# A change to a kernel

A Trainium2 kernel in Tile. Each change is traced through the code before it is run; then its result is given, and at the end why.

## The inputs

From the reference program:

~~~python
D_MODEL = 1024
BATCH = 1
SEQ = 2048
DEPTH = 1
DEC_BATCH = 8
DEC_SEQ = 1
PAST_LEN = 2048
PAGE_SIZE = 128
N_HEADS = 8
N_KV_HEADS = 2
HEAD_DIM = 64
GROUP = N_HEADS // N_KV_HEADS
ATTN_W = N_HEADS * HEAD_DIM
KV_W = N_KV_HEADS * HEAD_DIM
CONV_CH = D_MODEL - ATTN_W
MIX_W = ATTN_W + CONV_CH
IN_W = ATTN_W + 2 * KV_W + 2 * CONV_CH
CONV_WIDTH = 31
WINDOW = 128
BLOCK = 128
N_BUCKETS = 32
MAX_DISTANCE = WINDOW
N_META = 16
D_FF = 4 * D_MODEL
EPS = 1e-6
kernel_name = "hymba_swa_sink_conformer_conv_decoder_step"
_drawn_inputs = setup_inputs
def setup_inputs(seed: int = 0) -> dict:
    key = jax.random.key(seed)
    ks = jax.random.split(key, 20)
    f = jnp.float32
    nrm = lambda k, shape, sc: jax.random.normal(k, shape, f) * sc
    return {
        'x_prompt': nrm(ks[0], (BATCH, SEQ, D_MODEL), 1.0),
        'x_sample': nrm(ks[1], (DEC_BATCH, DEC_SEQ, D_MODEL), 1.0),
        'cache_k': nrm(ks[2], (DEPTH, DEC_BATCH, WINDOW, N_KV_HEADS, HEAD_DIM), 1.0),
        'cache_v': nrm(ks[3], (DEPTH, DEC_BATCH, WINDOW, N_KV_HEADS, HEAD_DIM), 1.0),
        'state_conv': nrm(ks[4], (DEPTH, DEC_BATCH, CONV_WIDTH - 1, CONV_CH), 0.5),
        'meta_tokens': nrm(ks[5], (N_META, D_MODEL), 1.0),
        'rel_bias': nrm(ks[6], (N_BUCKETS, N_HEADS), 0.5),
        'norm1_g': 1.0 + nrm(ks[7], (DEPTH, D_MODEL), 0.02),
        'w_in': nrm(ks[8], (DEPTH, D_MODEL, IN_W), D_MODEL ** -0.5),
        'attn_sinks': nrm(ks[9], (DEPTH, N_HEADS), 0.5),
        'conv_w': nrm(ks[10], (DEPTH, CONV_WIDTH, CONV_CH), CONV_WIDTH ** -0.5),
        'conv_b': nrm(ks[11], (DEPTH, CONV_CH), 0.02),
        'conv_ln_g': 1.0 + nrm(ks[12], (DEPTH, CONV_CH), 0.02),
        'conv_ln_b': nrm(ks[13], (DEPTH, CONV_CH), 0.02),
        'w_out': nrm(ks[14], (DEPTH, MIX_W, D_MODEL), MIX_W ** -0.5),
        'norm2_g': 1.0 + nrm(ks[15], (DEPTH, D_MODEL), 0.02),
        'w_up': nrm(ks[16], (DEPTH, D_MODEL, D_FF), D_MODEL ** -0.5),
        'w_down': nrm(ks[17], (DEPTH, D_FF, D_MODEL), D_FF ** -0.5),
        'norm_f_g': 1.0 + nrm(ks[18], (D_MODEL,), 0.02),
    }
def setup_inputs(seed=0):
    import zlib
    import numpy as np
    out = dict(_drawn_inputs(seed))
    spreads = {}
    factors = {'norm1_g': 2.726,
     'attn_sinks': 23.185,
     'conv_b': 3.195,
     'conv_ln_g': 15.09,
     'conv_ln_b': 39.698,
     'norm2_g': 9.615,
     'norm_f_g': 25.254}
    for name, (base, spread) in spreads.items():
        noise = np.random.default_rng([zlib.crc32(name.encode()), seed]).standard_normal(out[name].shape)
        drawn = base * np.exp(spread * noise) if base else spread * noise
        out[name] = __import__('jax').numpy.asarray(drawn.astype(out[name].dtype))
    for name, factor in factors.items():
        out[name] = (out[name] * factor).astype(out[name].dtype)
    return out
~~~

## The kernel

This version passes the check below. Parts that the changes do not touch are left out, as marked.

~~~python
from contextlib import ExitStack
import concourse.bass as bass
import concourse.tile as tile
from concourse import mybir
from concourse.masks import make_identity
F32 = mybir.dt.float32
F32R = mybir.dt.float32r
AF = mybir.ActivationFunctionType
ALU = mybir.AluOpType
PSUM = bass.MemoryType.PSUM
D = 1024
SEQ = 2048
NMETA = 16
NSMP = 8
HD = 64
NH = 8
WIN = 128
CW = 31
EPS = 1e-6
NEG = -1.0e30
PT = [384, 448, 448, 448, 320]
BQ = [128, 112, 112, 112, 80]
NT = len(PT)
RT = [PT[i] + (NSMP if i == NT - 1 else 0) for i in range(NT)]
TI = [RT[i] + (NMETA if i == 0 else 0) for i in range(NT)]
OFF = [TI[i] - RT[i] for i in range(NT)]
XO = [8 * sum(TI[:i]) for i in range(NT)]
YO = [8 * sum(RT[:i]) for i in range(NT)]
TM = max(TI)
TS = max(TM, CW - 1 + TI[0])
EW = 384
S_IN, S_OUT, S_FF = 0, 14, 22
NSLAB_W = 86
G1, G2, GF, CWT, CB, LG, LB, SK, SKR = 0, 8, 16, 24, 148, 152, 156, 160, 168
NSMALL = 169
HR = [slice(0, HD), slice(HD, 2 * HD)]
STEP = "step"
class Background:
    def __init__(self, clock):
        self.clock = clock
        self.gens = []
    def add(self, gen, first=False):
        if first:
            self.gens.insert(0, gen)
        else:
            self.gens.append(gen)
        return gen
    def step(self, budget):
        t0 = self.clock[0]
        for g in list(self.gens):
            while True:
                if self.clock[0] - t0 >= budget:
                    return
                try:
                    r = next(g)
                except StopIteration:
                    self.gens.remove(g)
                    break
                if r is STEP:
                    break
    def drain(self, gens=None):
        while any(g in self.gens for g in gens) if gens is not None else self.gens:
            self.step(DRAIN)
def trunk(tc, x_in, w_all, smalls, rel, ck, cv, sconv, y_out, kv_out, ck_out, cv_out, up_out, us_out):
    nc = tc.nc
    with ExitStack() as ctx:
        cp = ctx.enter_context(tc.tile_pool(name="cp", bufs=1))
        tp = ctx.enter_context(tc.tile_pool(name="tp", bufs=NSLOT))
        tm = ctx.enter_context(tc.tile_pool(name="tm", bufs=NTMP))
        sl = ctx.enter_context(tc.tile_pool(name="sl", bufs=3))
        at = ctx.enter_context(tc.tile_pool(name="at", bufs=1))
        dr = ctx.enter_context(tc.tile_pool(name="dr", bufs=1, space=bass.MemoryType.DRAM))
        pm = ctx.enter_context(tc.tile_pool(name="pm", bufs=3, space=PSUM))
        pa = ctx.enter_context(tc.tile_pool(name="pa", bufs=2, space=PSUM))
        p1 = ctx.enter_context(tc.tile_pool(name="p1", bufs=1, space=PSUM))
        def ahead(gen, off, cond=None):
            while True:
                try:
                    if off and (cond is None or cond()):
                        with tc.high_priority(off):
                            r = next(gen)
                    else:
                        r = next(gen)
                except StopIteration:
                    return
                yield r
        clock = [0.0]
        def dcost(ap, extra=0.0):
            n = 1
            for s in ap.shape[1:]:
                n *= s
            clock[0] += n / 960.0 + 0.07 + extra
        def tt(out, a, b, op):
            dcost(out)
            return nc.vector.tensor_tensor(out, a, b, op=op)
        def stt(out, a, s, b, op0, op1):
            dcost(out, 0.06)
            return nc.vector.scalar_tensor_tensor(out, a, s, b, op0=op0, op1=op1)
        def ts(out, a, s1, s2, op0, op1=None):
            dcost(out)
            if op1 is None:
                return nc.vector.tensor_scalar(out, a, s1, None, op0=op0)
            return nc.vector.tensor_scalar(out, a, s1, s2, op0=op0, op1=op1)
        def recip(out, a):
            dcost(out)
            clock[0] += out.shape[-1] * 0.0054
            return nc.vector.reciprocal(out, a)
        def act(out, a, f, bias=0.0, scale=1.0, accum_out=None):
            if accum_out is None:
                return nc.scalar.activation(out, a, f, bias=bias, scale=scale)
            return nc.scalar.activation(out, a, f, bias=bias, scale=scale, accum_out=accum_out)
        def cpy(out, a):
            return nc.scalar.copy(out, a)
        def f(ap):
            return ap.bitcast(F32)
        def slot(dt=F32):
            t = tp.tile([128, TS], dt, tag="t", name="t")
            return t
        def tmp(dt=F32):
            t = tm.tile([128, TM], dt, tag="m", name="m")
            return t
        def misc(main=False):
            if main:
                t = pm.tile([128, 512], F32, tag="mm", name="mx")
            else:
                t = p1.tile([128, 512], F32, tag="st", name="st")
            return t
        def mm(out, lhsT, rhs, start, stop):
            return nc.tensor.matmul(out, lhsT, rhs, start=start, stop=stop)
        sm = cp.tile([128, NSMALL], F32, name="sm")
        nc.scalar.dma_start(sm, smalls)
        relt = tp.tile([128, TM], F32, tag="t", name="relt")
        nc.gpsimd.dma_start(relt[:33, :8 + EW], rel)
        idn = cp.tile([128, 128], F32, name="idn")
        make_identity(nc, idn)
        ones = cp.tile([128, 128], F32, name="ones")
        nc.vector.memset(ones, 1.0)
        epst = cp.tile([128, 1], F32, name="epst")
        nc.vector.memset(epst, EPS)
        sq0 = cp.tile([128, 1], F32, name="sq0")
        act(sq0, epst, AF.Sqrt)
        bias = cp.tile([128, NH, 256], F32, name="bias")
        scr = dr.tile([NSMP, NH, EW], F32, name="scr")
# ... lines 144 to 147 left out
        def dma_slab():
            k = pos["dma"]
            if k >= len(order):
                return
            r = sl.tile([128, 8, 128], F32, tag="raw", name="raw", bufs=NRAW)
            nc.sync.dma_start(r, w_all[order[k]].rearrange("p (k m) -> p k m", k=8))
            raws[k] = r
            pos["dma"] += 1
        def split_slab():
# ... lines 157 to 162 left out
            hi = sl.tile([128, 8, 128], F32R, tag="whi", name="whi", bufs=NSPL)
            lo = sl.tile([128, 8, 128], F32R, tag="wlo", name="wlo", bufs=NSPL)
# ... lines 165 to 169 left out
        def flush():
            while pend:
                pend.pop(0)()
        bg = Background(clock)
        cur = [0]
        def pe_step(hi, lo, n, evac, budget, late=False, parts=1, keep=False):
            k = cur[0]
            if not keep:
                cur[0] += 1
            while pos["split"] <= min(k + LA, len(order) - 1):
                split_slab()
            while pos["dma"] < min(k + LA + 1 + NRAW, len(order)):
                dma_slab()
            if late:
                flush()
            wh, wl = split[k] if keep else split.pop(k)
            ps = pm.tile([128, 512], F32, tag="mm", name="mm")
            o = ps[:, :n]
            seq = []
            if late:
                for c in range(8):
                    seq += [(wh, hi, c), (wh, lo, c), (wl, hi, c)]
            else:
                for c in range(8):
                    seq += [(wh, hi, c), (wh, lo, c)]
                seq += [(wl, hi, c) for c in range(8)]
            cut = [len(seq) * (p + 1) // parts for p in range(parts)]
            for j, (w, a, c) in enumerate(seq):
                mm(o, w[:, c, :], a[c], j == 0, j == len(seq) - 1)
                if j + 1 == cut[0]:
                    old = list(pend)
                    pend.clear()
                    for e in old:
                        e()
                if j + 1 in cut:
                    bg.step(budget / parts)
            pend.append(lambda: evac(ps))
        onesr = cp.tile([128, 128], F32R, name="onesr")
        nc.vector.tensor_copy(onesr, ones)
        def colsum(a, n, main=False):
            hi = tmp(F32R)
            lo = tmp(F32R)
            cpy(hi[:, :n], a[:, :n])
            tt(lo[:, :n], a[:, :n], f(hi[:, :n]), ALU.subtract)
            ps = misc(main)
            mm(ps[:, :n], onesr, hi[:, :n], True, False)
            mm(ps[:, :n], onesr, lo[:, :n], False, True)
            return ps
        def rstd(a, n, scale, quick, main=False):
            if not quick:
# ... lines 220 to 223 left out
                rs = tm.tile([128, TM], F32, tag="rs", name="rs", bufs=2)
# ... lines 225 to 232 left out
            r = at.tile([128, 4], F32, tag="rq", name="rq", bufs=2)
# ... lines 234 to 246 left out
            rs = tm.tile([128, TM], F32, tag="rs", name="rs", bufs=2)
            cpy(rs[:, :n], ps[:, :n])
            yield rs
        def norm_stats(chunks, n, ready=None, quick=False):
            ssum = None
            prev = None
            for c in range(8):
# ... lines 254 to 260 left out
                elif c == 1:
                    ssum = tm.tile([128, TM], F32, tag="ss", name="ss", bufs=2)
# ... lines 263 to 267 left out
        def run_stats(gen, box):
            for r in gen:
                if r is None or r is STEP:
                    yield r
                else:
                    box.append(r)
# ... lines 274 to 278 left out
            def fin(p):
                c, h = p
                tt(lo[c][:, :n], h[:, :n], f(hi[c][:, :n]), ALU.subtract)
# ... lines 282 to 293 left out
        st = [dict() for _ in range(NT)]
        def load_x(i):
            ch = []
            for c in range(8):
                t = slot()
                q = nc.gpsimd if i == 1 else nc.sync
                q.dma_start(t[:, :TI[i]], x_in[:, XO[i] + c * TI[i]:XO[i] + (c + 1) * TI[i]])
                ch.append(t)
            return ch
        def norm1_gen(i):
            x = st[i]["x"] = load_x(i)
            yield STEP
            st[i]["h1h"], st[i]["h1l"] = [], []
            yield from norm_split(x, TI[i], G1, st[i]["h1h"], st[i]["h1l"], quick="a%d" % i in QUICK)
        def norm1_first():
            s = st[0]
            n = TI[0]
            dma_slab()
# ... lines 312 to 317 left out
            for c in range(8):
                hi = slot(F32R)
                lo = slot(F32R)
                act(hi[:, :n], x[c][:, :n], AF.Copy, scale=sm[:, G1 + c:G1 + c + 1])
                stt(lo[:, :n], x[c][:, :n], sm[:, G1 + c:G1 + c + 1], f(hi[:, :n]), ALU.mult, ALU.subtract)
                s["h1h"].append(hi)
                s["h1l"].append(lo)
            split_slab()
            box = []
            for _ in run_stats(norm_stats(x, n, quick="a0" in QUICK), box):
                pass
            s["rs"] = slot()
            cpy(s["rs"][:, :n], box[0][:, :n])
            return g1
        def win_alloc(i):
            n = TI[i]
            s = st[i]
            if i == 0:
                k0 = slot(F32R)
                k1 = slot(F32R)
                l0 = slot(F32R)
                l1 = slot(F32R)
                vt = slot()
                s["kh"], s["kl"], s["vt"], s["ko"] = [k0[:, :n], k1[:, :n]], [l0[:, :n], l1[:, :n]], vt[:, :n], 0
                s["u"] = []
                for c in range(4):
                    t = slot()
                    nc.vector.memset(t[:, :CW - 1], 0.0)
                    s["u"].append(t[:, :CW - 1 + n])
            else:
                kk = at.tile([128, 4, 128 + TM], F32R, tag="kk", name="kk")
                vt = at.tile([128, 128 + TM], F32, tag="vt", name="vt")
                s["kh"], s["kl"], s["vt"], s["ko"] = [kk[:, 0], kk[:, 1]], [kk[:, 2], kk[:, 3]], vt[:, :], 128
                s["kk"] = kk
                u = at.tile([128, 4, CW - 1 + TM], F32, tag="u", name="u")
                s["u"] = [u[:, c, :] for c in range(4)]
            s["q"] = {}
        def win_evac(i, m):
            n = TI[i]
            ev = win_evac_scaled(i, m)
            if i > 0:
                return ev
            def ev0(ps):
                t = tmp()
                tt(t[:, :n], ps[:, :n], st[0]["rs"][:, :n], ALU.mult)
                ev(t)
            return ev0
        def win_evac_scaled(i, m):
            n = TI[i]
            s = st[i]
            last = i == NT - 1
            if m < 8:
                c = m // 2
                if m % 2 == 0:
                    def ev(ps):
                        sg = tmp()
                        act(sg[:, :n], ps[:, :n], AF.Sigmoid)
                        s["sg"] = sg
                else:
                    def ev(ps):
                        u = s["u"][c]
                        if i > 0:
                            cpy(u[:, :CW - 1], st[i - 1]["uh"][:, c, :])
                        tt(u[:, CW - 1:CW - 1 + n], ps[:, :n], s["sg"][:, :n], ALU.mult)
                        if "uh" not in s:
                            uh = at.tile([128, 4, CW - 1], F32, tag="uh", name="uh", bufs=2)
                            s["uh"] = uh
                        e = CW - 1 + OFF[i] + PT[i]
                        cpy(s["uh"][:, c, :], u[:, e - (CW - 1):e])
                        s.setdefault("udone", []).append(c)
                        if c == 3 and last:
                            nc.gpsimd.dma_start(up_out, s["uh"])
            elif m == 8:
                def ev(ps):
                    o = s["ko"]
                    if i > 0:
                        p = st[i - 1]["khist"]
                        cpy(s["kk"][:, :, :128], f(p))
                    for kv in range(2):
# ... lines 397 to 404 left out
                    if last:
                        e0 = OFF[i] + PT[i]
                        kvo = at.tile([128, 2, 128 + NSMP], F32, tag="kvo", name="kvo")
                        s["kvo"] = kvo
                        cpy(kvo[:, 0, :], ps[:, e0 - 128:e0 + NSMP])
                    else:
                        kn = at.tile([128, 4, 128], F32R, tag="khist", name="khist")
# ... lines 412 to 419 left out
            elif m == 9:
                def ev(ps):
                    o = s["ko"]
                    if i > 0:
                        cpy(s["vt"][:, :128], st[i - 1]["vhist"])
                    cpy(s["vt"][:, o:o + n], ps[:, :n])
                    e = o + OFF[i] + PT[i]
                    if last:
                        cpy(s["kvo"][:, 1, :], s["vt"][:, e - 128:e + NSMP])
                        nc.gpsimd.dma_start(kv_out, s["kvo"])
                    else:
                        vn = at.tile([128, 128], F32, tag="vhist", name="vhist")
                        cpy(vn, s["vt"][:, e - 128:e])
                        s["vhist"] = vn
            else:
                def ev(ps):
                    c = m - 10
                    for kv in range(2):
                        hr, xr = HR[kv], HR[1 - kv]
                        q = slot(F32R)
                        s["q"][kv * 4 + c] = q
                        act(q[hr, :n], ps[hr, :n], AF.Copy, scale=HD ** -0.5)
                        stt(q[xr, :n], ps[hr, :n], HD ** -0.5, f(q[hr, :n]), ALU.mult, ALU.subtract)
                    if last:
                        if c == 0:
                            qs = at.tile([128, NSMP, NH], F32, tag="qs", name="qs")
# ... lines 446 to 448 left out
                        for kv in range(2):
                            r = HR[kv]
                            act(s["qs"][r, :, kv * 4 + c], ps[r, e:e + NSMP], AF.Copy, scale=HD ** -0.5)
            return ev
        def win_step(i, m, budget, keep=False):
            n = TI[i]
            s = st[i]
            if "q" not in s:
                win_alloc(i)
            pe_step([t[:, :n] for t in s["h1h"]], [t[:, :n] for t in s["h1l"]], n, win_evac(i, m), budget,
                    parts=PARTS1 if i < 2 else 1, keep=keep)
        def cat_alloc(i):
            ch = at.tile([128, 4, TM], F32R, tag="cah", name="cah")
            cl = at.tile([128, 4, TM], F32R, tag="cal", name="cal")
            st[i]["cah"], st[i]["cal"] = ch, cl
        def attn_gen(i, blocks):
            s = st[i]
            bq = BQ[i]
            for b in blocks:
# ... lines 468 to 473 left out
                vps = misc()
                nc.tensor.transpose(vps[:na, 0:128], s["vt"][:, k0:kc], idn)
                nc.tensor.transpose(vps[:bq, 128:256], s["vt"][:, kc:kc + bq], idn)
                if i > 0 or NS0 == 1:
                    yield STEP
                vv = at.tile([128, 2, 4, HD], F32R, tag="vv", name="vv", bufs=2)
# ... lines 480 to 484 left out
                for kv in range(2):
                    hr, xr = HR[kv], HR[1 - kv]
                    sp = []
                    for c in range(4):
                        if c % 2 == 0:
                            t = pa.tile([128, 2, 256], F32, tag="s", name="s")
                            sp.append(t)
                        o = sp[-1][:bq, c % 2, :nk]
                        q = s["q"][kv * 4 + c]
                        mm(o, q[:, qc:qc + bq], s["kh"][kv][:, k0:k0 + nk], True, False)
                        mm(o, q[:, qc:qc + bq], s["kl"][kv][:, k0:k0 + nk], False, True)
                    if i > 0 or NS0 == 1:
                        yield STEP
                    p = at.tile([128, 4, 256], F32, tag="p", name="p", bufs=NPB)
                    mx = at.tile([128, 4], F32, tag="mx", name="mx", bufs=2)
                    nm = at.tile([128, 4], F32, tag="nm", name="nm", bufs=2)
                    es = at.tile([128, 4], F32, tag="es", name="es", bufs=2)
                    dn = at.tile([128, 4], F32, tag="dn", name="dn", bufs=2)
                    rd = at.tile([128, 4], F32, tag="rd", name="rd", bufs=2)
                    b0 = 128 - na
                    for c in range(4):
                        h = kv * 4 + c
                        dcost(p[:, c, :nk], 0.06)
                        nc.vector.tensor_tensor_reduce(
                            out=p[:bq, c, :nk], in0=sp[c // 2][:bq, c % 2, :nk], in1=bias[:bq, h, b0:b0 + nk],
                            scale=1.0, scalar=sm[:bq, SK + h:SK + h + 1], op0=ALU.add, op1=ALU.max,
                            accum_out=mx[:bq, c:c + 1])
                    ts(nm[:bq], mx[:bq], -1.0, None, ALU.mult)
                    tt(es[:bq], sm[:bq, SK + kv * 4:SK + kv * 4 + 4], mx[:bq], ALU.subtract)
                    act(es[:bq], es[:bq], AF.Exp)
                    for c in range(4):
                        act(p[:bq, c, :nk], p[:bq, c, :nk], AF.Exp, bias=nm[:bq, c:c + 1], accum_out=dn[:bq, c:c + 1])
                    yield STEP
                    tt(dn[:bq], dn[:bq], es[:bq], ALU.add)
                    recip(rd[:bq], dn[:bq])
                    for c in range(4):
                        act(p[:bq, c, :nk], p[:bq, c, :nk], AF.Copy, scale=rd[:bq, c:c + 1])
                    yield STEP
                    pp = []
                    for j, (a, r) in enumerate(((0, na), (na, bq))):
                        t = pa.tile([128, 512], F32, tag="pt", name="pt")
                        for c in range(4):
                            nc.tensor.transpose(t[:r, c * bq:(c + 1) * bq], p[:bq, c, a:a + r], idn[:bq, :bq])
                        pp.append(t)
                    if i > 0 or NS0 == 1:
                        yield STEP
                    pts = []
                    for j, r in ((0, na), (1, bq)):
                        ph = at.tile([128, 512], F32R, tag=f"ph{j}", name=f"ph{j}")
                        pl = at.tile([128, 512], F32R, tag=f"pl{j}", name=f"pl{j}")
                        cpy(ph[:r, :4 * bq], pp[j][:r, :4 * bq])
                        pts.append((ph, pl, r))
                    for j, r in ((0, na), (1, bq)):
                        tt(pts[j][1][:r, :4 * bq], pp[j][:r, :4 * bq], f(pts[j][0][:r, :4 * bq]), ALU.subtract)
                    if i > 0 or NS0 == 1:
                        yield STEP
                    ot = misc()
                    o = ot[:, :4 * bq]
                    for j, (ph, pl, r) in enumerate(pts):
                        w = vv[:r, j, 2 * kv:2 * kv + 2, :].rearrange("p k d -> p (k d)")
                        mm(o, w, ph[:r, :4 * bq], j == 0, False)
                        mm(o, w, pl[:r, :4 * bq], False, j == 1)
                    if i > 0 or NS0 == 1:
                        yield STEP
                    od = p[hr, :, :bq]
# ... lines 550 to 556 left out
        def sample_gen(i):
            s = st[i]
            e = OFF[i] + PT[i]
            qs = s["qs"]
            kvo = s["kvo"]
            nq = NSMP * NH
            sbias = at.tile([nq, 129], F32, tag="sbias", name="sbias")
            a = scr[:]
            nc.gpsimd.dma_start(sbias, bass.AP(tensor=a.tensor, offset=a.offset + 127, ap=[[EW, nq], [1, 129]]))
            scs = misc()
            def cache(src, b):
                t = at.tile([128, 128], F32, tag="ckb", name="ckb", bufs=2)
                nc.gpsimd.dma_start(t, src[:, b * 128:(b + 1) * 128])
                return t
            kbs = [cache(ck, 0), cache(ck, 1)]
            for b in range(NSMP):
                yield STEP
                kb = kbs.pop(0)
                if 0 < b < NSMP - 1:
                    kbs.append(cache(ck, b + 1))
                mm(scs[:, b * NH:(b + 1) * NH], kb, qs[:, b, :], True, True)
                nc.gpsimd.dma_start(ck_out[:, b * 128:(b + 1) * 128], kb)
                yield
            yield STEP
            sct = at.tile([128, nq], F32, tag="sct", name="sct")
            cpy(sct, scs[:, :nq])
            yield STEP
            ps = misc()
            nc.tensor.transpose(ps[:nq, :128], sct, idn)
            yield STEP
            srow = at.tile([nq, 129], F32, tag="srow", name="srow")
            cpy(srow[:, :128], ps[:nq, :128])
            yield STEP
            ps = misc()
            mm(ps[:nq, :NSMP], qs.rearrange("p b h -> p (b h)"), kvo[:, 0, 128:128 + NSMP], True, True)
            yield STEP
            dm = at.tile([nq, NSMP], F32, tag="dm", name="dm")
            nc.gpsimd.memset(dm, 1.0)
            nc.gpsimd.affine_select(out=dm, in_=dm, pattern=[[-NH, NSMP]], compare_op=ALU.is_ge, fill=0.0,
                                    base=0, channel_multiplier=1)
            nc.gpsimd.affine_select(out=dm, in_=dm, pattern=[[NH, NSMP]], compare_op=ALU.is_ge, fill=0.0,
                                    base=NH - 1, channel_multiplier=-1)
            yield STEP
            sself = at.tile([nq, NSMP], F32, tag="sself", name="sself")
            tt(sself, ps[:nq, :NSMP], dm, ALU.mult)
            nc.vector.tensor_reduce(srow[:, 128:129], sself, op=ALU.add, axis=mybir.AxisListType.X)
            mx = at.tile([nq, 4], F32, tag="smx", name="smx")
            tt(srow, srow, sbias, ALU.add)
            nc.vector.tensor_reduce(mx[:, 0:1], srow, op=ALU.max, axis=mybir.AxisListType.X)
            tt(mx[:, 0:1], mx[:, 0:1], sm[:nq, SKR:SKR + 1], ALU.max)
            ts(mx[:, 1:2], mx[:, 0:1], -1.0, None, ALU.mult)
            yield
            act(mx[:, 2:3], sm[:nq, SKR:SKR + 1], AF.Exp, bias=mx[:, 1:2])
            act(srow, srow, AF.Exp, bias=mx[:, 1:2], accum_out=mx[:, 3:4])
            yield STEP
            tt(mx[:, 3:4], mx[:, 3:4], mx[:, 2:3], ALU.add)
            recip(mx[:, 3:4], mx[:, 3:4])
            ts(srow, srow, mx[:, 3:4], None, ALU.mult)
            ts(sself, dm, srow[:, 128:129], None, ALU.mult)
            yield STEP
            ps = misc()
            nc.tensor.transpose(ps[:, 0:nq], srow[:, :128], idn[:nq, :nq])
            nc.tensor.transpose(ps[:NSMP, nq:2 * nq], sself, idn[:nq, :nq])
            nc.tensor.transpose(ps[:NSMP, 2 * nq:2 * nq + 128], kvo[:, 1, 128:128 + NSMP], idn)
            yield STEP
            pT = at.tile([128, nq], F32, tag="spT", name="spT")
            pS = at.tile([NSMP, nq + 128], F32, tag="spS", name="spS")
            cpy(pT, ps[:, 0:nq])
            cpy(pS, ps[:NSMP, nq:2 * nq + 128])
            yield STEP
            po = misc()
            vbs = [cache(cv, 0), cache(cv, 1)]
            for b in range(NSMP):
                yield STEP
                vb = vbs.pop(0)
                if 0 < b < NSMP - 1:
                    vbs.append(cache(cv, b + 1))
                mm(po[:, b * NH:(b + 1) * NH], vb, pT[:, b * NH:(b + 1) * NH], True, True)
                nc.gpsimd.dma_start(cv_out[:, b * 128:(b + 1) * 128], vb)
                yield
            mm(po[:, nq:2 * nq], pS[:, nq:nq + 128], pS[:, 0:nq], True, True)
            yield STEP
            oc = at.tile([128, nq], F32, tag="soc", name="soc")
            cpy(oc, po[:, 0:nq])
            tt(oc, po[:, nq:2 * nq], oc, ALU.add)
            yield
            for kv in range(2):
                hr = HR[kv]
                ov = oc[hr].rearrange("p (b k c) -> p k c b", b=NSMP, k=2)[:, kv]
                ch = s["cah"][hr, :, e:e + NSMP]
                cpy(ch, ov)
                tt(s["cal"][hr, :, e:e + NSMP], ov, f(ch), ALU.subtract)
            yield
        def conv_gen(i):
            s = st[i]
            n = PT[i]
            r = RT[i]
            o = OFF[i]
            cvs = s["cvs"] = {}
            pre = [slot() for _ in range(4)] if i == 0 else None
            s["pre"] = pre
            todo = [c for c in range(4) if i > 0 or c not in CPE]
            groups = [todo[j:j + CG] for j in range(0, len(todo), CG)]
            def taps(c, a):
                u = s["u"][c]
                wc = CWT + c * CW
                while c not in s.get("udone", []):
                    yield STEP
                ts(a[:, :n], u[:, o:o + n], sm[:, wc:wc + 1], sm[:, CB + c:CB + c + 1], ALU.mult, ALU.add)
                yield
                for k in range(1, CW):
                    stt(a[:, :n], u[:, o + k:o + k + n], sm[:, wc + k:wc + k + 1], a[:, :n], ALU.mult, ALU.add)
                    yield
            acc = {}
            for gr in groups:
                live = []
                for c in gr:
                    acc[c] = pre[c] if pre else slot()
                    live.append(taps(c, acc[c]))
                while live:
                    stuck = True
                    for g in list(live):
                        rv = next(g, 0)
                        if rv == 0:
                            live.remove(g)
                            stuck = False
                        elif rv is None:
                            stuck = False
                            yield
                    if stuck and live:
                        yield STEP
            for c in todo:
                a = acc[c]
                u = s["u"][c]
                wc = CWT + c * CW
                if i == NT - 1:
                    sct = tmp()
                    sc = sct[:, :NSMP * CW].rearrange("p (b k) -> p b k", b=NSMP)
                    nc.gpsimd.dma_start(sc[:, :, :CW - 1], sconv[:, c])
                    cpy(sc[:, :, CW - 1], u[:, CW - 1 + o + n:CW - 1 + o + n + NSMP])
                    nc.gpsimd.dma_start(us_out[:, c], sc)
                    prt = tmp()
                    pr = prt[:, :NSMP * CW].rearrange("p (b k) -> p b k", b=NSMP)
                    wv = sm[:, wc:wc + CW].unsqueeze(1).broadcast_to([128, NSMP, CW])
                    tt(pr, sc, wv, ALU.mult)
                    nc.vector.tensor_reduce(a[:, n:r], pr, op=ALU.add, axis=mybir.AxisListType.X)
                    ts(a[:, n:r], a[:, n:r], sm[:, CB + c:CB + c + 1], None, ALU.add)
                    yield
                cvs[c] = a
            while len(cvs) < 4:
                yield STEP
            s["ln"] = True
            su = tmp()
            tt(su[:, :r], cvs[0][:, :r], cvs[1][:, :r], ALU.add)
# ... lines 711 to 715 left out
            if "m%d" % i in QUICK:
                ps = misc(i < LNM)
                mm(ps[:, :r], ones, su[:, :r], True, True)
            else:
                ps = colsum(su, r, i < LNM)
            yield STEP
            for c in range(4):
                stt(cvs[c][:, :r], ps[:, :r], -1.0 / 512, cvs[c][:, :r], ALU.mult, ALU.add)
                yield
            ssum = tm.tile([128, TM], F32, tag="ss", name="ss", bufs=2)
            prev = None
            for c in range(4):
                sq = tmp()
                act(sq[:, :r], cvs[c][:, :r], AF.Square)
                if c == 0:
                    prev = sq
                elif c == 1:
                    tt(ssum[:, :r], prev[:, :r], sq[:, :r], ALU.add)
                else:
                    tt(ssum[:, :r], ssum[:, :r], sq[:, :r], ALU.add)
                yield
            yield STEP
            box = []
            yield from run_stats(rstd(ssum, r, 1.0 / 512, "l%d" % i in QUICK, i < LNM), box)
            rs = box[0]
            yield
            s["cvh"], s["cvl"] = [], []
            for c in range(4):
                t = cvs[c]
                sg = tmp()
                b = sm[:, LB + c:LB + c + 1]
                stt(t[:, :r], t[:, :r], sm[:, LG + c:LG + c + 1], rs[:, :r], ALU.mult, ALU.mult)
                act(sg[:, :r], t[:, :r], AF.Sigmoid, bias=b)
                stt(t[:, :r], t[:, :r], b, sg[:, :r], ALU.add, ALU.mult)
                yield
            while s.get("adone", 0) < PT[i] // BQ[i]:
                yield STEP
            for c in range(4):
                t = cvs[c]
                hi = slot(F32R)
                lo = slot(F32R)
                cpy(hi[:, :r], t[:, :r])
                s["cvh"].append(hi)
                s["cvl"].append(lo)
                yield
            for c in range(4):
                tt(s["cvl"][c][:, :r], cvs[c][:, :r], f(s["cvh"][c][:, :r]), ALU.subtract)
                yield
        def conv_pe_gen(i):
            s = st[i]
            n = RT[i]
            o = OFF[i]
            while "cvs" not in s:
                yield STEP
            dgs = [slot(), slot()]
            for c in CPE:
                while c not in s.get("udone", []):
                    yield STEP
                u = s["u"][c]
                ps = pm.tile([128, 512], F32, tag="mm", name="cps")
                for k in range(CW):
                    j = CWT + c * CW + k
                    dg = dgs[k // 3 % 2][:, k % 3 * 128:k % 3 * 128 + 128]
                    act(dg, idn, AF.Copy, scale=sm[:, j:j + 1])
                    mm(ps[:, :n], dg, u[:, o + k:o + k + n], k == 0, k == CW - 1)
                    if k % PEK == PEK - 1:
                        yield STEP
                yield STEP
                a = s["pre"][c]
                act(a[:, :n], ps[:, :n], AF.Identity, bias=sm[:, CB + c:CB + c + 1])
                s["cvs"][c] = a
                yield STEP
        def wout_step(i, m, budget):
            s = st[i]
            n = RT[i]
            hi = [s["cah"][:, c, :n] for c in range(4)] + [t[:, :n] for t in s["cvh"]]
            lo = [s["cal"][:, c, :n] for c in range(4)] + [t[:, :n] for t in s["cvl"]]
            if m == 0:
                s["x2"] = []
            xr = slot()
            c0 = XO[i] + m * TI[i] + OFF[i]
            nc.sync.dma_start(xr[:, :n], x_in[:, c0:c0 + n])
            def ev(ps):
                tt(xr[:, :n], ps[:, :n], xr[:, :n], ALU.add)
                s["x2"].append(xr)
            pe_step(hi, lo, n, ev, budget)
        def norm2_gen(i):
            s = st[i]
            s["h2h"], s["h2l"] = [], []
            while "x2" not in s:
                yield STEP
            yield from norm_split(s["x2"], RT[i], G2, s["h2h"], s["h2l"], ready=lambda c: len(s["x2"]) > c,
                                  quick="b%d" % i in QUICK)
        def up_step(i, fc, budget):
            s = st[i]
            n = RT[i]
            if fc % 8 == 0:
                s["hh"], s["hl"] = [], []
            def ev(ps):
                r = tmp()
                act(r[:, :n], ps[:, :n], AF.Relu)
                h = tmp()
                act(h[:, :n], r[:, :n], AF.Square)
                hh = slot(F32R)
                hl = slot(F32R)
                cpy(hh[:, :n], h[:, :n])
                tt(hl[:, :n], h[:, :n], f(hh[:, :n]), ALU.subtract)
                s["hh"].append(hh)
                s["hl"].append(hl)
            pe_step([t[:, :n] for t in s["h2h"]], [t[:, :n] for t in s["h2l"]], n, ev, budget)
        def down_step(i, g, d, budget):
            s = st[i]
            n = RT[i]
            def ev(ps):
                y = s["x2"][d]
                tt(y[:, :n], ps[:, :n], y[:, :n], ALU.add)
                if g == 3:
                    s["ydone"] = d + 1
            if d == 0:
                flush()
            pe_step([t[:, :n] for t in s["hh"]], [t[:, :n] for t in s["hl"]], n, ev, budget, late=d == 0)
        def final_gen(i):
            s = st[i]
            n = RT[i]
            s.setdefault("ydone", 0)
            box = []
            yield from run_stats(norm_stats(s["x2"], n, ready=lambda c: s["ydone"] > c,
                                             quick="f%d" % i in QUICK), box)
            rs = box[0]
            for c in range(8):
                y = s["x2"][c]
                stt(y[:, :n], y[:, :n], sm[:, GF + c:GF + c + 1], rs[:, :n], ALU.mult, ALU.mult)
                q = (nc.sync, nc.scalar)[c % 2] if i == NT - 1 else nc.gpsimd
                q.dma_start(y_out[:, YO[i] + c * n:YO[i] + (c + 1) * n], y[:, :n])
                yield
        def bias_setup():
            ps = misc()
            mm(ps[:NH, :EW], relt[:33, 0:NH], relt[:33, 8:8 + EW], True, True)
            e = slot()
            cpy(e[:NH, :EW], ps[:NH, :EW])
            nc.gpsimd.dma_start(scr.rearrange("p h x -> h p x"),
                                e[:NH, :EW].unsqueeze(1).broadcast_to([NH, NSMP, EW]))
            a = scr[:]
            flip = slot()
            nc.gpsimd.memset(flip[:, :128], 0.0)
            nc.gpsimd.affine_select(out=flip[:, :128], in_=flip[:, :128], compare_op=ALU.not_equal, fill=1.0,
                                    base=-127, pattern=[[1, 128]], channel_multiplier=1)
            rows = []
            for j in range(2):
                t = at.tile([128, 4, 256], F32, tag="p", name="brow", bufs=NPB)
                nc.gpsimd.dma_start(t, bass.AP(tensor=a.tensor, offset=a.offset + 4 * j * EW,
                                               ap=[[1, 128], [EW, 4], [1, 256]]))
                rows.append(t)
            return flip, rows
        def bias_flip(flip, rows):
            for h in range(0, NH, 2):
                ps = misc()
                mm(ps, flip[:, :128], rows[h // 4][:, h % 4:h % 4 + 2, :], True, True)
                cpy(bias[:, h:h + 2, :], ps.rearrange("p (h j) -> p h j", h=2))
        def ff_budget(i, up):
            t = 24 * (RT[i] / 2400.0 + 0.0025)
            full = max(0.5, t - 1.2 - RT[i] / 960.0 - 0.2)
            nxt = PT[min(i + 1, NT - 1)]
            return min(full, FB * (0.24 * nxt + 16) / 64)
# ... lines 880 to 907 left out
        for i in range(NT):
            last = i == NT - 1
            if not last:
                prog.append(("bg", i + 1))
            cut = 56 if i == NT - 2 else 64
            for k in range(cut):
                if k == 56 and i + 2 < NT:
                    prog.append(("n1", i + 2))
                prog.append(("ff", i) + ff_order[k])
            if not last:
                prog.append(("sync_bg",))
                if cut == 64:
# ... lines 920 to 932 left out
                prog.append(("sync_n2", i + 1))
            else:
                prog.append(("fin", i))
        for op in prog:
            if op[0] == "in":
                order.append(S_IN + op[2])
            elif op[0] == "in2":
                order.append(S_IN + op[1])
            elif op[0] == "out":
                order.append(S_OUT + op[2])
            elif op[0] == "ff":
                _, i, t, g, k = op
                order.append(S_FF + g * 16 + (k if t == "u" else 8 + k))
        g1 = norm1_first()
        gens = {}
        nin = 0
        cat_alloc(0)
        for op in prog:
            k = op[0]
            if k == "in":
                _, i, m = op
                if i == 0:
                    if nin == N1AT:
                        gens["n1"] = [bg.add(g1)]
                    if nin == BAT:
                        rows = bias_setup()
                    if nin == BAT + 3:
                        bias_flip(*rows)
                    nin += 1
                win_step(i, m, 24 * (TI[i] / 2400.0) - 1.2 - 0.6)
            elif k == "in2":
                m = op[1]
                win_step(0, m, 24 * (TI[0] / 2400.0) - 1.2 - 0.6, keep=True)
                win_step(1, m, 24 * (TI[1] / 2400.0) - 0.6)
            elif k == "conv0":
                flush()
                gens["conv"] = [bg.add(ahead(conv_gen(0), HP0, lambda: "ln" in st[0])), bg.add(conv_pe_gen(0), True)]
            elif k == "attn0":
                flush()
                gens["attn"] = [bg.add(attn_gen(0, range(j, PT[0] // BQ[0], NS0)), A0F) for j in reversed(range(NS0))]
            elif k == "out":
                _, i, m = op
                wout_step(i, m, ff_budget(i, False))
            elif k == "ff":
                _, i, t, g, c = op
                b = ff_budget(i, t == "u")
                if t == "u":
                    up_step(i, g * 8 + c, b)
                else:
                    down_step(i, g, c, b)
            elif k == "bg":
                i = op[1]
                flush()
                cat_alloc(i)
                gens["attn"] = [bg.add(attn_gen(i, range(j, PT[i] // BQ[i], NS1))) for j in range(NS1)]
                if i == NT - 1:
                    gens["attn"].append(bg.add(sample_gen(i)))
                gens["conv"] = [bg.add(ahead(conv_gen(i), HPC, lambda: "ln" in st[i]))]
            elif k == "sync_bg":
                flush()
                bg.drain(gens["attn"] + gens["conv"])
            elif k == "n1":
                gens["n1"] = [bg.add(norm1_gen(op[1]))]
            elif k == "sync_n1":
                bg.drain(gens["n1"])
            elif k == "n2":
                gens["n2"] = [bg.add(ahead(norm2_gen(op[1]), HPN if op[1] else HPN0))]
            elif k == "sync_n2":
                flush()
                bg.drain(gens["n2"])
            elif k == "fin":
                gens["fin"] = [bg.add(ahead(final_gen(op[1]), HPF if op[1] == NT - 1 else 0))]
                if op[1] == NT - 1:
                    flush()
                    bg.drain()
NSLOT = 52
NTMP = 5
NRAW = 2
NSPL = 3
LA = 1
DRAIN = 1.5
FB = 1.6
SH = 2
SH0 = 0
LNM = 1
NM = False
HP0 = 300
HPC = 0
HPN = 0
HPN0 = 300
HPF = 0
COV = 5
BAT = 1
N1AT = 3
A0F = False
QUICK = ["a0", "a1", "l0", "m0", "b0", "f4"]
NS0 = 2
NS1 = 1
NPB = 2
PEK = 16
CG = 1
PARTS1 = 4
CPE = [3]
def _pack(inp):
    import numpy as np
    A = lambda n: np.asarray(inp[n], dtype=np.float32)
    xp, xs, meta = A("x_prompt")[0], A("x_sample")[:, 0], A("meta_tokens")
    cols = []
    p = 0
    for i in range(NT):
        parts = [xp[p:p + PT[i]]]
        if i == 0:
            parts.insert(0, meta)
        if i == NT - 1:
            parts.append(xs)
        t = np.concatenate(parts, 0)
        cols.append(t.T.reshape(8, 128, -1).transpose(1, 0, 2).reshape(128, -1))
        p += PT[i]
    x_in = np.concatenate(cols, 1)
    def slab(w):
        n = w.shape[1] // 128
        return w.reshape(8, 128, n, 128).transpose(2, 1, 0, 3).reshape(n, 128, 1024)
    heads = np.array([[c * 64 + np.arange(64), (c + 4) * 64 + np.arange(64)] for c in range(4)]).reshape(-1)
    w = A("w_in")[0]
    a0, b0 = 768, 1280
    order = []
    for c in range(4):
        order += [b0 + c * 128 + np.arange(128), a0 + c * 128 + np.arange(128)]
    order += [512 + np.arange(128), 640 + np.arange(128), heads]
    w_in = w[:, np.concatenate(order)]
    w_out = A("w_out")[0][np.concatenate([heads, 512 + np.arange(512)])]
    sl = [slab(w_in), slab(w_out)]
    up, dn = slab(A("w_up")[0]), A("w_down")[0]
    for g in range(4):
        sl += [up[g * 8:(g + 1) * 8], slab(dn[g * 1024:(g + 1) * 1024])]
    w_all = np.concatenate(sl, 0)
    fm = lambda v: v.reshape(-1, 128).T
    cw = A("conv_w")[0]
    sinks = A("attn_sinks")[0]
    skr = np.zeros((128, 1), np.float32)
    skr[:64, 0] = np.broadcast_to(sinks[None], (8, 8)).reshape(-1)
    smalls = np.concatenate([
        fm(A("norm1_g")[0]), fm(A("norm2_g")[0]), fm(A("norm_f_g")),
        cw.reshape(CW, 4, 128).transpose(2, 1, 0).reshape(128, -1),
        fm(A("conv_b")[0]), fm(A("conv_ln_g")[0]), fm(A("conv_ln_b")[0]),
        np.broadcast_to(sinks[None], (128, 8)), skr], 1)
    dist = 255 - np.arange(EW)
    dd = np.clip(dist, 0, 128)
    large = 16 + (np.log(np.maximum(dd, 1).astype(np.float32) / np.float32(16)) / np.float32(np.log(8.0))
                  * np.float32(16)).astype(np.int32)
    bucket = np.where(dd < 16, dd, np.minimum(large, 31))
    ok = (dist >= 0) & (dist <= 128)
    oh = np.zeros((33, EW), np.float32)
    oh[bucket[ok], np.nonzero(ok)[0]] = 1.0
    oh[32, ~ok] = NEG
    rel = np.concatenate([np.concatenate([A("rel_bias"), np.ones((1, 8), np.float32)], 0), oh], 1)
    ck = A("cache_k")[0].transpose(2, 3, 0, 1).reshape(128, 8 * 128)
    cv = A("cache_v")[0].transpose(1, 0, 2, 3).reshape(128, 8 * 128)
    sc = A("state_conv")[0].transpose(2, 0, 1).reshape(4, 128, 8, CW - 1).transpose(1, 0, 2, 3)
    return dict(x_in=x_in, w_all=w_all, smalls=smalls, rel=rel, ck=ck, cv=cv, sconv=sc)
_OUTS = [
    ("y_out", (128, 8 * sum(RT))), ("kv_out", (128, 2, 128 + NSMP)), ("ck_out", (128, 1024)),
    ("cv_out", (128, 1024)), ("up_out", (128, 4, CW - 1)), ("us_out", (128, 4, NSMP, CW)),
]
def build(shapes):
    import concourse.bacc as bacc
    nc = bacc.Bacc("TRN2", target_bir_lowering=False, num_devices=1, dynamic_dma_scratch_size=8192)
    args = [nc.dram_tensor(n, s, F32, kind="ExternalInput").ap() for n, s in shapes.items()]
    args += [nc.dram_tensor(n, s, F32, kind="ExternalOutput").ap() for n, s in _OUTS]
    with tile.TileContext(nc, schedule_with_timeline_sim=True) as tc:
        trunk(tc, *args)
    return nc
def kernel(**inputs):
# ... lines 1106 to 1117 left out
    nvp = np.ascontiguousarray(kv[:, 1, :128].T.reshape(1, 1, 128, 2, HD))
    ncp = np.ascontiguousarray(r["up_out"].transpose(2, 1, 0).reshape(1, 1, CW - 1, 512))
    ko = r["ck_out"].reshape(2, HD, 8, 128).transpose(2, 3, 0, 1)
    vo = r["cv_out"].reshape(128, 8, 2, HD).transpose(1, 0, 2, 3)
# ... lines 1122 to 1124 left out
    nvs = np.ascontiguousarray(np.concatenate([vo[:, 1:], vn], 1)[None])
    ncs = np.ascontiguousarray(r["us_out"][..., 1:].transpose(2, 3, 1, 0).reshape(1, 8, CW - 1, 512))
    return y_prompt, y_sample, nkp, nvp, ncp, nks, nvs, ncs
~~~

## The check

Each version is built for the chip and then run in the instruction-level simulator with its race detector on. The run must end, and the outputs must be finite and agree with the reference within bounds. A version can fail by a data race, a semaphore race, a deadlock, NaN or inf, wrong values, a read of memory that it has not written, or a refusal by the build. The simulator fills memory that was never written with NaN and refuses most reads of bytes that still belong to an earlier tile. Tile gives a tile its slot at its first write; tiles of one tag take their slots in the order in which the code first writes them, while other ready work may be reordered; a deadlock over slots is found when the kernel is built.

## Change 1, to the kernel above

~~~diff
--- before.py
+++ after.py
@@ -655,7 +655,7 @@
             cvs = s["cvs"] = {}
             pre = [slot() for _ in range(4)] if i == 0 else None
             s["pre"] = pre
-            todo = [c for c in range(4) if i > 0 or c not in CPE]
+            todo = [c for c in range(4) if i > 0 or c not in CPOOL]
             groups = [todo[j:j + CG] for j in range(0, len(todo), CG)]
             def taps(c, a):
                 u = s["u"][c]
@@ -761,28 +761,23 @@
             for c in range(4):
                 tt(s["cvl"][c][:, :r], cvs[c][:, :r], f(s["cvh"][c][:, :r]), ALU.subtract)
                 yield
-        def conv_pe_gen(i):
+        def conv_pool_gen(i):
             s = st[i]
             n = RT[i]
             o = OFF[i]
             while "cvs" not in s:
                 yield STEP
-            dgs = [slot(), slot()]
-            for c in CPE:
+            for c in CPOOL:
                 while c not in s.get("udone", []):
                     yield STEP
                 u = s["u"][c]
-                ps = pm.tile([128, 512], F32, tag="mm", name="cps")
-                for k in range(CW):
-                    j = CWT + c * CW + k
-                    dg = dgs[k // 3 % 2][:, k % 3 * 128:k % 3 * 128 + 128]
-                    act(dg, idn, AF.Copy, scale=sm[:, j:j + 1])
-                    mm(ps[:, :n], dg, u[:, o + k:o + k + n], k == 0, k == CW - 1)
-                    if k % PEK == PEK - 1:
-                        yield STEP
-                yield STEP
                 a = s["pre"][c]
-                act(a[:, :n], ps[:, :n], AF.Identity, bias=sm[:, CB + c:CB + c + 1])
+                wc = CWT + c * CW
+                nc.gpsimd.tensor_scalar(a[:, :n], u[:, o:o + n], sm[:, wc:wc + 1], sm[:, CB + c:CB + c + 1],
+                                        op0=ALU.mult, op1=ALU.add)
+                for k in range(1, CW):
+                    nc.gpsimd.scalar_tensor_tensor(a[:, :n], u[:, o + k:o + k + n], sm[:, wc + k:wc + k + 1],
+                                                   a[:, :n], op0=ALU.mult, op1=ALU.add)
                 s["cvs"][c] = a
                 yield STEP
         def wout_step(i, m, budget):
@@ -966,7 +961,7 @@
                 win_step(1, m, 24 * (TI[1] / 2400.0) - 0.6)
             elif k == "conv0":
                 flush()
-                gens["conv"] = [bg.add(ahead(conv_gen(0), HP0, lambda: "ln" in st[0])), bg.add(conv_pe_gen(0), True)]
+                gens["conv"] = [bg.add(ahead(conv_gen(0), HP0, lambda: "ln" in st[0])), bg.add(conv_pool_gen(0), True)]
             elif k == "attn0":
                 flush()
                 gens["attn"] = [bg.add(attn_gen(0, range(j, PT[0] // BQ[0], NS0)), A0F) for j in reversed(range(NS0))]
@@ -1029,10 +1024,9 @@
 NS0 = 2
 NS1 = 1
 NPB = 2
-PEK = 16
 CG = 1
 PARTS1 = 4
-CPE = [3]
+CPOOL = [0]
 def _pack(inp):
     import numpy as np
     A = lambda n: np.asarray(inp[n], dtype=np.float32)
~~~

### Trace

1. The hunks, in order.
   - `conv_gen`: the `todo` filter reads `CPOOL` instead of `CPE`. It touches the channel list for i = 0 and the `pre` tiles (pool `tp`, tag "t").
   - `conv_pe_gen` becomes `conv_pool_gen`. Two `slot()` tiles `dgs`, one `pm` tile "cps" (tag "mm"), 31 ScalarE copies, 31 matmuls and one Identity activation go. One `nc.gpsimd.tensor_scalar` and 30 `nc.gpsimd.scalar_tensor_tensor` arrive, on `pre[c]`, `u[c]` and `sm`.
   - "conv0" op: the added generator has the new name, still with `first=True`.
   - Constants: `PEK` goes, and `CPE = [3]` becomes `CPOOL = [0]`.

2. Channel cover. For i = 0, `todo = [c for c in range(4) if i > 0 or c not in CPOOL]` gives [1, 2, 3], and with CG = 1 the groups are [1], [2], [3]. `for c in CPOOL` gives [0]. All four keys of `cvs` are therefore set: three by `cvs[c] = a` in `conv_gen`, one by `s["cvs"][c] = a` in the new generator. Both hold the same dict, from `cvs = s["cvs"] = {}`. For i > 0 `todo` is [0, 1, 2, 3] as before and `pre` is None. The new generator is added only for i = 0, so `s["pre"][c]` is never indexed on None.

3. Can the generators spin for ever while the program is emitted? `conv_pool_gen(0)` is inserted in front of `conv_gen(0)`, so its first turn finds no "cvs" and yields STEP. `Background.step` then moves on, and a later `conv_gen` turn sets `s["cvs"]` and `s["pre"]`. On a following turn the pool generator waits for 0 in `udone`, which is appended by the evac of m = 1 (`c = m // 2` = 0, odd m). Channel 0 is the earliest of the four, so this wait is no longer than the old one on channel 3.
   It then emits 31 instructions, sets `cvs[0]` and yields STEP. `conv_gen` holds at `while len(cvs) < 4: yield STEP`, so its next turn can proceed. The new generator never advances `clock`, but every stop it makes is STEP or the end of the generator, so the inner `while True` always leaves. `conv_gen` on channel 3 now waits on `udone`; that wait also yields STEP through the `stuck` branch. No loop remains.

4. Indices of the new operands. i = 0: n = RT[0] = 384, o = OFF[0] = 16, and u has CW - 1 + TI[0] = 430 columns.
   - k = 0 reads u[16:400].
   - k = 15 reads u[31:415].
   - k = 30 reads u[46:430], which ends exactly at the last column.
   - Columns 0..29 come from `nc.vector.memset(t[:, :CW - 1], 0.0)`, and 30..429 from the evac's `tt(u[:, CW - 1:CW - 1 + n], ...)` with n = 400. Every byte read has been written.
   - The weight columns are 24 + 0·31 + k, that is 24 to 54, and the bias is CB + 0 = 148. All lie inside the 169 columns of `sm`, loaded by DMA.
   - `a` is 448 columns wide (TS = max(448, 430)); 384 are written.

5. Is the arithmetic the same convolution? k = 0 gives u·w0 + b. Each later tap gives u·wk + a, in the operand order of the `stt` wrapper (tensor, scalar, op0 mult, tensor, op1 add). This matches `taps` of `conv_gen`, where n = PT[0] = 384, the same count as RT[0] = 384. Bias is added once, in the first instruction; the removed Identity activation had carried it. The LayerNorm code reads `cvs[0][:, :r]` with r = 384, fully written. The values are fp32 sums in the same order as the DVE path, so rounding is no concern.

6. Are the operands legal for GpSimd? `pre[0]` and `u[0]` are `slot()` tiles in SBUF; `sm` is in SBUF. No PSUM operand appears: the only PSUM tile, "cps", is gone. The Trainium skill forbids PSUM to GpSimd (PSUM — Partial Sum Buffer), and that rule is met. All dtypes are F32. The scalars are [128, 1] F32 columns starting at partition 0, and both scalars of the `tensor_scalar` share a dtype. The inputs start in one quadrant. The Trainium skill does not say whether `scalar_tensor_tensor` in particular has a Pool form; it does describe two-input elementwise work there as merely slower. This remains a residual build risk, not a finding.

7. Same-engine ordering. Tap k reads `a`, written by tap k - 1, and writes it in place. Could a Q7 core read what another core is still writing? The skill's GPSIMD Engine Reference warns that consecutive Pool instructions are no barrier between cores, the danger being partitions that a different core wrote. Here each instruction covers partitions 0..127 with the same start, so core k reads only its own sixteen. Beyond that, Tile tracks the RAW and WAW on tile `a` and places the required waits. The in-place access has identical input and output patterns, so no shifted overlap exists.

8. Cross-engine ordering. `u[0]` is written by VectorE (memset and evac) and read by Pool. `s["pre"][0]` is written by Pool and read by VectorE in `tt(su[:, :r], cvs[0][:, :r], cvs[1][:, :r], ALU.add)`. Both edges go through ordinary tile accesses, emitted writer first: `udone` gates the reads of u, and `cvs` gates the reader of `a`. Tile orders them and the slot reuse after them. The removed matmuls took their waits on `dgs` and "cps" with them; nothing else reads those tiles.

9. Slots of tag "t". Does the new order of first writes raise the peak? Before: four `pre` plus two `dgs`. After: four `pre`. `pre[0]` was first written by VectorE in channel 0's turn and is now written by Pool once u[0] exists. The DVE tiles come in sequence 1, 2, 3, so the last of them is still reached after two DVE channels, as `pre[2]` was. The two slots that lived alongside channel 3's taps are gone. u[3] is now held until its DVE taps end, and u[0] until Pool ends; both precede the `len(cvs) < 4` release, after which the LayerNorm follows. Tag "mm" loses a tile held over 31 matmuls. Pressure falls in both pools.

10. Could the Pool queue close a cycle? It also issues the `bias_setup` memset, `affine_select` and DMAs, the x loads of tile 1 (`nc.gpsimd if i == 1`) and later `y_out`. A run of 31 two-input ops, each on the order of 0.8 µs or more for 384 elements, holds later Pool work back by roughly 25 to 30 µs. The taps themselves need only u[0], `sm` and `pre[0]`, all produced by work emitted earlier. The high-priority part of `conv_gen` begins only after "ln", when the Pool taps have already been emitted, so raising it makes it wait on Pool without Pool waiting on it. Some time is lost, with no cycle in the printed lines.

11. Leftover names. `conv_pe_gen`, `CPE` and `PEK` have no reader left in the printed code. Parts of `conv_gen`, `norm_split` and the program list are left out and are not guessed at.

12. Weighing. No printed line gives a fault. The riskiest new access is the Pool read of `u[0]` up to column 430 with an in-place `a`. It is closed by the 430-column tile, the `udone` gate and Tile's tracking. The rest of the doubt lies with build acceptance of the Pool `scalar_tensor_tensor`, and a little with slot scheduling. The forecast is that the version passes.

Verdict before the run: it passes the check (chance of passing: 78 in 100).

### Result

The version was refused by the build.

~~~text
ValueError: I-945: Engine Pool is invalid for TensorScalarPtr instruction. Must be DVE. A scalar_tensor_tensor runs only on the Vector engine (DVE), and the compiler refuses the program. Use nc.vector.scalar_tensor_tensor
  line 458, in win_step: pe_step([t[:, :n] for t in s["h1h"]], [t[:, :n] for t in s["h1l"]], n, win_evac(i, m), budget,
  line 205, in pe_step: bg.step(budget / parts)
  line 55, in step: r = next(g)
  line 779, in conv_pool_gen: nc.gpsimd.scalar_tensor_tensor(a[:, :n], u[:, o + k:o + k + n], sm[:, wc + k:wc + k + 1],
~~~

## Trying a fix

The message refuses `scalar_tensor_tensor` on Pool: the build requires DVE. Its line 779 is the call that change 1 put inside `for k in range(1, CW)` of `conv_pool_gen`; lines 458, 205 and 55 are only the path through `win_step`, `pe_step` and `Background.step`. With `CPOOL = [0]`, the generator waits for 0 in `udone`, issues `nc.gpsimd.tensor_scalar` without refusal, and raises at k = 1. Step 6 raised this doubt but left it open. No other printed line issues this operation on Pool. `nc.vector`, as the message suggests, would undo the move to Pool. A repair must keep the 30 later taps there: multiply u by the tap weight into a scratch tile, then add that tile to `a`. The scratch needs 384 columns; a 448-column `slot()` serves.

~~~diff
--- before.py
+++ after.py
@@ -774,9 +774,11 @@
                 a = s["pre"][c]
                 wc = CWT + c * CW
+                pt = slot()
                 nc.gpsimd.tensor_scalar(a[:, :n], u[:, o:o + n], sm[:, wc:wc + 1], sm[:, CB + c:CB + c + 1],
                                         op0=ALU.mult, op1=ALU.add)
                 for k in range(1, CW):
-                    nc.gpsimd.scalar_tensor_tensor(a[:, :n], u[:, o + k:o + k + n], sm[:, wc + k:wc + k + 1],
-                                                   a[:, :n], op0=ALU.mult, op1=ALU.add)
+                    nc.gpsimd.tensor_scalar(pt[:, :n], u[:, o + k:o + k + n], sm[:, wc + k:wc + k + 1], None,
+                                            op0=ALU.mult)
+                    nc.gpsimd.tensor_tensor(a[:, :n], pt[:, :n], a[:, :n], op=ALU.add)
                 s["cvs"][c] = a
                 yield STEP
~~~

The 31 taps become 61 Pool instructions: one biased multiply, then 30 multiplies and 30 adds. The `tensor_scalar` form already got past its call in the failing build, and `tensor_tensor` add is an ordinary Pool operation. Tile orders the reuse of `pt`. The new risk is one tag "t" slot, but its first and last uses are emitted without a yield between them, where the base version held two `dgs`. A slot deadlock therefore seems unlikely, and a pass likely. Chance of passing: 85 in 100.

The patched version passed the check.

The run confirms that the split taps build and that the patched version passes the check; it was not run on a chip. The patch cures the fault: the refused operation is gone from Pool, and channel 0 of the first tile stays there. It gives up the fused tap: 30 fused instructions become 30 multiplies and 30 adds, with one more "t" slot.

## Why change 1 failed

The deciding rule is the builder's, stated in its message: a `scalar_tensor_tensor` belongs to the Vector engine, whatever the shapes, dtypes and memories. Before the change, every printed use of it went through `stt`, which calls `nc.vector.scalar_tensor_tensor`, and channel 3 of the first tile was convolved on TensorE, so no fused tap reached Pool.

On a chip. The build refuses this version, so no program exists and nothing reaches a chip.

The trace in hindsight. Step 6 went wrong. It named the deciding question, whether `scalar_tensor_tensor` has a Pool form, and then left it as "a residual build risk, not a finding". It carried over a remark that two-input elementwise work on Pool is slower, which the Trainium skill (GPSIMD Engine Reference) illustrates with `tensor_tensor`, to a fused op with a pointer scalar. Step 12 called the Pool read of `u[0]` the riskiest new access and closed it, left most of the remaining doubt with the call that was refused, and still forecast a pass.

Before the change, the printed Pool compute is only `memset` and `affine_select`. That is a hint, not proof; the refusal follows for someone who knows the builder's engine rule.

Step 10's "31 two-input ops" is off by one: the first is a one-input `tensor_scalar`, so 30 are two-input. Its times stand only as an estimate, since nothing was timed.

To carry over. When a change puts an instruction on another engine, check that this very instruction is allowed there; a scalar_tensor_tensor is allowed only on the Vector engine, though tensor_scalar and tensor_tensor were accepted on Pool in the patched version.
